# First adaLN stage rebalanced: the row scaling of x moves from the Vector to the Scalar engine, and the eight first modulation units are re-split between Vector and Tensor engines

A Trainium2 kernel in raw Bass, reviewed for correctness before it was run.

## The reference

~~~python
import math
import jax, jax.numpy as jnp
from jax import lax
import numpy as np
D_MODEL = 1024
BATCH = 1
SEQ = 512
DEPTH = 1
CHUNK = 64
LOOKBACK_CHUNKS = 8
Q_BLOCK = 128
HEAD_DIM = 64
N_HEADS_A = 8
N_HEADS_B = 8
WIDTH_A = N_HEADS_A * HEAD_DIM
WIDTH_B = N_HEADS_B * HEAD_DIM
REL_CLIP = 128
N_IN = 3 * WIDTH_A + 3 * WIDTH_B + N_HEADS_B + 2 * D_MODEL
_SPLITS = list(np.cumsum([WIDTH_A, WIDTH_A, WIDTH_A, WIDTH_B, WIDTH_B, WIDTH_B,
                          N_HEADS_B, D_MODEL])[:].astype(int))
N_EXPERTS = 64
TOP_K = 8
N_GROUPS = 8
TOPK_GROUPS = 4
EXPERT_FF = 256
SHARED_FF = 256
ROUTED_SCALE = 2.5
EXPERT_BLOCK = 256
EPS = 1e-6
NEG_INF = -1e30
kernel_name = "hybrid_chunked_fox_moe_adaln_trunk"
def rms_norm(x, g):
    xf = x.astype(jnp.float32)
    y = xf * lax.rsqrt(jnp.mean(xf * xf, axis=-1, keepdims=True) + EPS)
    return (y * g.astype(jnp.float32)).astype(x.dtype)
def modulate(h, shift, scale):
    return h * (1.0 + scale[:, None, :]) + shift[:, None, :]
def chunk_band_attention(q, k, v, rel_table):
    B, H, S, dh = q.shape
    n_chunks = S // CHUNK
    pad = LOOKBACK_CHUNKS * CHUNK
    band = pad + CHUNK
    k_pad = jnp.pad(k, ((0, 0), (0, 0), (pad, 0), (0, 0)))
    v_pad = jnp.pad(v, ((0, 0), (0, 0), (pad, 0), (0, 0)))
    qi = jnp.arange(CHUNK)[:, None]
    kj = jnp.arange(band)[None, :]
    rel = qi + pad - kj
    bias = rel_table[:, jnp.clip(rel, -REL_CLIP, REL_CLIP) + REL_CLIP]
    bias = bias.astype(jnp.float32)
    scale = 1.0 / math.sqrt(dh)
    def one_chunk(n):
        start = n * CHUNK
        qn = lax.dynamic_slice_in_dim(q, start, CHUNK, axis=2)
        kn = lax.dynamic_slice_in_dim(k_pad, start, band, axis=2)
        vn = lax.dynamic_slice_in_dim(v_pad, start, band, axis=2)
        s = jnp.einsum('bhqd,bhkd->bhqk', qn, kn).astype(jnp.float32) * scale + bias
        valid = (start - pad + kj) >= 0
        p = jax.nn.softmax(jnp.where(valid, s, NEG_INF), axis=-1)
        return jnp.einsum('bhqk,bhkd->bhqd', p.astype(vn.dtype), vn)
    out = lax.map(one_chunk, jnp.arange(n_chunks))
    return out.transpose(1, 2, 0, 3, 4).reshape(B, H, S, dh)
def forgetting_attention(q, k, v, log_f):
    B, H, S, dh = q.shape
    cum = jnp.cumsum(log_f, axis=-1)
    scale = 1.0 / math.sqrt(dh)
    kpos = jnp.arange(S)[None, :]
    def one_block(i):
        start = i * Q_BLOCK
        qb = lax.dynamic_slice_in_dim(q, start, Q_BLOCK, axis=2)
        cq = lax.dynamic_slice_in_dim(cum, start, Q_BLOCK, axis=2)
        s = jnp.einsum('bhqd,bhkd->bhqk', qb, k).astype(jnp.float32) * scale
        s = s + cq[..., :, None] - cum[..., None, :]
        causal = kpos <= (start + jnp.arange(Q_BLOCK))[:, None]
        p = jax.nn.softmax(jnp.where(causal, s, NEG_INF), axis=-1)
        return jnp.einsum('bhqk,bhkd->bhqd', p.astype(v.dtype), v)
    out = lax.map(one_block, jnp.arange(S // Q_BLOCK))
    return out.transpose(1, 2, 0, 3, 4).reshape(B, H, S, dh)
def hybrid_mixer(h, w_in, b_fgate, qn_a, kn_a, qn_b, kn_b, rel_table, w_proj_a, w_proj_b, w_out):
    B, S, _ = h.shape
    z = h @ w_in
    qa, ka, va, qb, kb, vb, f_raw, ga, gb = jnp.split(z, _SPLITS, axis=-1)
    def heads(u):
        return u.reshape(B, S, -1, HEAD_DIM)
    def to_bhsd(u):
        return u.transpose(0, 2, 1, 3)
    qa = to_bhsd(rms_norm(heads(qa), qn_a))
    ka = to_bhsd(rms_norm(heads(ka), kn_a))
    qb = to_bhsd(rms_norm(heads(qb), qn_b))
    kb = to_bhsd(rms_norm(heads(kb), kn_b))
    ya = chunk_band_attention(qa, ka, to_bhsd(heads(va)), rel_table)
    log_f = jax.nn.log_sigmoid((f_raw + b_fgate).astype(jnp.float32)).transpose(0, 2, 1)
    yb = forgetting_attention(qb, kb, to_bhsd(heads(vb)), log_f)
    def merge_heads(y):
        return y.transpose(0, 2, 1, 3).reshape(B, S, -1)
    ua = merge_heads(ya) @ w_proj_a
    ub = merge_heads(yb) @ w_proj_b
    m = jax.nn.sigmoid(ga) * ua + jax.nn.sigmoid(gb) * ub
    return m @ w_out
def swiglu(t, wg, wu, wd):
    return (jax.nn.silu(t @ wg) * (t @ wu)) @ wd
def routed_experts(t, idx, w, wg, wu, wd):
    T, D = t.shape
    K = idx.shape[1]
    E = wg.shape[0]
    A = T * K
    G = EXPERT_BLOCK
    n_blocks = (A + G - 1) // G + E
    P = n_blocks * G
    flat_e = idx.reshape(-1)
    flat_tok = jnp.repeat(jnp.arange(T, dtype=jnp.int32), K)
    flat_w = w.reshape(-1)
    order = jnp.argsort(flat_e)
    se, stok, sw = flat_e[order], flat_tok[order], flat_w[order]
    counts = jnp.bincount(flat_e, length=E)
    starts = jnp.cumsum(counts) - counts
    padded = ((counts + G - 1) // G) * G
    pends = jnp.cumsum(padded)
    pstarts = pends - padded
    dest = pstarts[se] + (jnp.arange(A) - starts[se])
    buf_tok = jnp.full((P,), T, jnp.int32).at[dest].set(stok)
    buf_w = jnp.zeros((P,), flat_w.dtype).at[dest].set(sw)
    block_e = jnp.minimum(jnp.searchsorted(pends, jnp.arange(n_blocks) * G, side='right'), E - 1)
    t_pad = jnp.concatenate([t, jnp.zeros((1, D), t.dtype)], axis=0)
    def one_block(args):
        tok, e = args
        xb = t_pad[tok]
        return swiglu(xb, wg[e], wu[e], wd[e])
    out = lax.map(one_block, (buf_tok.reshape(n_blocks, G), block_e)).reshape(P, D)
    out = out * buf_w[:, None].astype(out.dtype)
    y = jnp.zeros((T + 1, D), out.dtype).at[buf_tok].add(out)[:T]
    return y.astype(t.dtype)
def moe_ffn(h, w_router, router_bias, wg, wu, wd, wgs, wus, wds):
    B, S, D = h.shape
    t = h.reshape(-1, D)
    T = t.shape[0]
    scores = jax.nn.sigmoid((t @ w_router).astype(jnp.float32))
    biased = scores + router_bias.astype(jnp.float32)
    per_group = N_EXPERTS // N_GROUPS
    grp = lax.top_k(biased.reshape(T, N_GROUPS, per_group), 2)[0].sum(-1)
    gidx = lax.top_k(grp, TOPK_GROUPS)[1]
    gmask = jnp.any(jnp.arange(N_GROUPS)[None, None, :] == gidx[:, :, None], axis=1)
    emask = jnp.repeat(gmask, per_group, axis=1)
    _, idx = lax.top_k(jnp.where(emask, biased, -jnp.inf), TOP_K)
    wsel = jnp.take_along_axis(scores, idx, axis=-1)
    wsel = wsel / jnp.sum(wsel, axis=-1, keepdims=True) * ROUTED_SCALE
    routed = routed_experts(t, idx, wsel, wg, wu, wd)
    shared = swiglu(t, wgs, wus, wds)
    return (routed + shared).reshape(B, S, D)
def setup_inputs(seed: int = 0) -> dict:
    key = jax.random.key(seed)
    ks = jax.random.split(key, 24)
    f32 = jnp.float32
    def nrm(k, shape, scale):
        return jax.random.normal(k, shape, f32) * scale
    L, D = DEPTH, D_MODEL
    return {
        "x": nrm(ks[0], (BATCH, SEQ, D), 1.0),
        "c": nrm(ks[1], (BATCH, D), 1.0),
        "ada_w": nrm(ks[2], (L, D, 6 * D), 0.5 * D ** -0.5),
        "ada_b": nrm(ks[3], (L, 6 * D), 0.02),
        "mix_norm_g": 1.0 + nrm(ks[4], (L, D), 0.05),
        "w_in": nrm(ks[5], (L, D, N_IN), D ** -0.5),
        "b_fgate": jax.random.uniform(ks[6], (L, N_HEADS_B), f32, 1.0, 4.0),
        "qn_a": 1.0 + nrm(ks[7], (L, HEAD_DIM), 0.05),
        "kn_a": 1.0 + nrm(ks[8], (L, HEAD_DIM), 0.05),
        "qn_b": 1.0 + nrm(ks[9], (L, HEAD_DIM), 0.05),
        "kn_b": 1.0 + nrm(ks[10], (L, HEAD_DIM), 0.05),
        "rel_bias": nrm(ks[11], (L, N_HEADS_A, 2 * REL_CLIP + 1), 0.5),
        "w_proj_a": nrm(ks[12], (L, WIDTH_A, D), WIDTH_A ** -0.5),
        "w_proj_b": nrm(ks[13], (L, WIDTH_B, D), WIDTH_B ** -0.5),
        "w_out": nrm(ks[14], (L, D, D), D ** -0.5),
        "ffn_norm_g": 1.0 + nrm(ks[15], (L, D), 0.05),
        "w_router": nrm(ks[16], (L, D, N_EXPERTS), D ** -0.5),
        "router_bias": nrm(ks[17], (L, N_EXPERTS), 0.01),
        "w_gate_e": nrm(ks[18], (L, N_EXPERTS, D, EXPERT_FF), D ** -0.5),
        "w_up_e": nrm(ks[19], (L, N_EXPERTS, D, EXPERT_FF), D ** -0.5),
        "w_down_e": nrm(ks[20], (L, N_EXPERTS, EXPERT_FF, D), EXPERT_FF ** -0.5),
        "w_gate_s": nrm(ks[21], (L, D, SHARED_FF), D ** -0.5),
        "w_up_s": nrm(ks[22], (L, D, SHARED_FF), D ** -0.5),
        "w_down_s": nrm(ks[23], (L, SHARED_FF, D), SHARED_FF ** -0.5),
    }
def reference(x, c, ada_w, ada_b, mix_norm_g, w_in, b_fgate, qn_a, kn_a, qn_b, kn_b, rel_bias,
              w_proj_a, w_proj_b, w_out, ffn_norm_g, w_router, router_bias,
              w_gate_e, w_up_e, w_down_e, w_gate_s, w_up_s, w_down_s):
    c_act = jax.nn.silu(c)
    for l in range(DEPTH):
        mod = c_act @ ada_w[l] + ada_b[l]
        sh1, sc1, g1, sh2, sc2, g2 = jnp.split(mod, 6, axis=-1)
        h = modulate(rms_norm(x, mix_norm_g[l]), sh1, sc1)
        x = x + g1[:, None, :] * hybrid_mixer(h, w_in[l], b_fgate[l], qn_a[l], kn_a[l], qn_b[l],
                                              kn_b[l], rel_bias[l], w_proj_a[l], w_proj_b[l],
                                              w_out[l])
        h = modulate(rms_norm(x, ffn_norm_g[l]), sh2, sc2)
        x = x + g2[:, None, :] * moe_ffn(h, w_router[l], router_bias[l], w_gate_e[l], w_up_e[l],
                                         w_down_e[l], w_gate_s[l], w_up_s[l], w_down_s[l])
    return x
_drawn_inputs = setup_inputs
def setup_inputs(seed=0):
    import zlib
    import numpy as np
    out = dict(_drawn_inputs(seed))
    spreads = {}
    factors = {'mix_norm_g': 3.594,
     'qn_a': 7.682,
     'kn_a': 8.0,
     'qn_b': 7.954,
     'kn_b': 6.779,
     'rel_bias': 2.778}
    for name, (base, spread) in spreads.items():
        noise = np.random.default_rng([zlib.crc32(name.encode()), seed]).standard_normal(out[name].shape)
        drawn = base * np.exp(spread * noise) if base else spread * noise
        out[name] = __import__('jax').numpy.asarray(drawn.astype(out[name].dtype))
    for name, factor in factors.items():
        out[name] = (out[name] * factor).astype(out[name].dtype)
    return out
~~~

## The kernel before

This version passed the check below.

Parts that the change does not touch are left out, as marked.

~~~python
import contextlib
import numpy as np
import concourse.bass as bass
from concourse import mybir
P = 128
D = 1024
S = 512
DH = 64
HA = 8
NH = 16
NT = S // P
KD = D // P
E = 64
NG = 8
TOPG = 4
TOPK = 8
F = 256
EPS = 1e-6
ROUTED_SCALE = 2.5
REL = 128
NTAB = 2 * REL + 1
EXT = 640
N_ADA = 6 * D
HC = 256
SEG = 512
DA = DH + 2
NBLK = 64 + 36
NEXT = NBLK - E
MAXPAIRS = 48
NEG = -1e30
NOROW = 8192.0
NOTOK = 1024.0
T_HI, T_LO, R_HI, R_LO, W_1, W_2, W_3, NCOL = range(8)
SLN = 4
C_ID, C_TEX, C_TIN, C_ONE, C_SLOT = 0, 128, 256, 384, 512
C_TOKG, C_TOKR, C_M, C_E, C_LOW, C_SC, C_NEG1 = 640, 644, 648, 684, 685, 749, 757
C_TOK3 = 757 + 128
C_N = C_TOK3 + 12
def constants():
    c = np.zeros((P, C_N), np.float32)
    p = np.arange(P)[:, None]
    f = np.arange(P)[None, :]
    c[:, C_ID:C_ID + P] = p == f
    c[:, C_TEX:C_TEX + P] = p < f
    c[:, C_TIN:C_TIN + P] = p <= f
    c[:, C_ONE:C_ONE + P] = 1.0
    c[:, C_SLOT:C_SLOT + P] = f + 1
    token = p + P * np.arange(NT)[None]
    c[:, C_TOKR:C_TOKR + NT] = token % 8 * TOPK
    c[:, C_TOK3 + T_HI:C_TOK3 + 12:3] = token // 8 * 8 - NOTOK
    c[:, C_TOK3 + T_LO:C_TOK3 + 12:3] = token % 8
    c[:, C_TOK3 + R_HI:C_TOK3 + 12:3] = token // 8 * 8 * TOPK - NOROW
    c[:, C_M:C_M + NEXT] = np.arange(NEXT)[None]
    c[:, C_E:C_E + 1] = p
    c[:, C_LOW:C_LOW + 64] = (np.arange(8)[None, :] < np.arange(8)[:, None]).reshape(1, 64)
    c[:, C_SC:C_SC + 3] = [EPS, DH * EPS, 1.0]
    c[:, C_NEG1:C_NEG1 + P] = -1.0
# ... lines 58 to 62 left out
def build(nc, a):
    f32, i32, bf16 = mybir.dt.float32, mybir.dt.int32, mybir.dt.bfloat16
    ALU, ACT, AX = mybir.AluOpType, mybir.ActivationFunctionType, mybir.AxisListType
    st = contextlib.ExitStack()
    with st:
        def sb(name, shape, dt=f32):
            return st.enter_context(nc.sbuf_tensor(name, shape, dt))
        def sem(name):
            return st.enter_context(nc.semaphore(name))
        h2_dram = nc.dram_tensor("h2_rows", (S, D), f32).ap()
        routed_dram = nc.dram_tensor("routed_rows", (S * TOPK, D), f32).ap()
        ext_dram = nc.dram_tensor("bias_rows", (HA, P, EXT), f32).ap()
        cst = sb("cst", [P, C_N])
        X = sb("X", [P, NT, D])
        MOD = sb("MOD", [P, 4, D])
        R_HT = sb("R_HT", [P, 4096])
        R_Z = sb("R_Z", [P, 12288])
        R_G = sb("R_G", [P, 8192])
        R_W = sb("R_W", [P, 8192])
        R_T = sb("R_T", [P, 4608])
        R_S = sb("R_S", [P, 3616])
        R_A = sb("R_A", [P, 1024])
        HT = R_HT[:, :].rearrange("p (k s) -> p k s", k=KD)
        Z = R_Z[:, :].rearrange("p (r t n) -> p r t n", r=3, t=NT)
        G = R_G[:, :].rearrange("p (r t n) -> p r t n", r=2, t=NT)
        WR = R_W[:, :].rearrange("p (b k n) -> p b k n", b=2, k=KD)
        AD = R_T[:, 0:4096].rearrange("p (b k n) -> p b k n", b=2, k=KD)
        AF = [R_Z[:, 2048 * u:2048 * (u + 1)].rearrange("p (k n) -> p k n", k=KD) for u in range(6)]\
            + [AD[:, 0], AD[:, 1]]
        ROWS = R_A[0:32, 0:P]
        ACC = R_A[:, :].rearrange("p (b n) -> p b n", b=4)
        HROW = R_S[:, 0:2048].rearrange("p (b n) -> p b n", b=2)
        JUNK = R_S[:, 2048:3072]
        SQT = R_S[:, 0:2048].rearrange("p (t n) -> p t n", t=NT)
        GN = R_G[:, 0:1024]
        QKT = R_HT[0:DA, 0:2048].rearrange("p (b r s) -> p b r s", b=2, r=2)
        PTS = R_HT[:, 2048:3328]
        TB = R_A[:, :].rearrange("p (b s) -> p b s", b=2)
        T4 = R_T[:, :].rearrange("p (h s) -> p h s", h=9)
        PB = R_S[:, 0:2560].rearrange("p (b s) -> p b s", b=2)
        QS = R_S[:, 2560:3616].rearrange("p (b r t d) -> p b r t d", b=2, r=2, t=NT)
        YT = R_T[:, 0:4096].rearrange("p (k s) -> p k s", k=KD)
        WPA = R_W[:, 0:4096].rearrange("p (k n) -> p k n", k=4)
        WPB = R_W[:, 4096:8192].rearrange("p (k n) -> p k n", k=4)
        MT = HT
        WO = R_Z[:, 0:8192].rearrange("p (k n) -> p k n", k=KD)
        H2T = YT
        WSGU = R_W[:, 0:4096].rearrange("p (k n) -> p k n", k=KD)
        WSD = R_W[:, 4096:6144].rearrange("p (k n) -> p k n", k=2)
        WRT = R_W[:, 6144:6656].rearrange("p (k n) -> p k n", k=KD)
        SILS = R_S[:, 1024:2048].rearrange("p (t n) -> p t n", t=NT)
        ACTS = R_S[:, 2048:3072].rearrange("p (t n) -> p t n", t=NT)
        RX = R_HT[:, 0:1400].bitcast(bf16).rearrange("p (j t c) -> p j t c", j=NBLK, t=NT)
        PM = R_HT[:, 1400:1800].rearrange("p (j t) -> p j t", j=NBLK)
# ... lines 117 to 120 left out
        GT = R_HT[:, 3336:3592].rearrange("p (t g u) -> p t g u", t=NT, g=NG)
        GE = R_HT[:, 3592:3848].rearrange("p (t g u) -> p t g u", t=NT, g=NG)
        SCT = R_A[0:E, 0:512]
        Q1T, WTT, RVT = R_A[0:E, 0:512], R_A[0:E, 512:1024], R_S[0:E, 3072:3584]
        WX = R_Z[:, :].rearrange("p (b n) -> p b n", b=2)
        WGU = [WX[:, b, 0:4096].rearrange("p (k n) -> p k n", k=KD) for b in range(2)]
        WDN = [WX[:, b, 4096:6144].rearrange("p (k n) -> p k n", k=2) for b in range(2)]
        XG = R_G[:, 0:2048].rearrange("p (b n) -> p b n", b=2)
        XT = R_G[:, 2048:4096].rearrange("p (b k s) -> p b k s", b=2, k=KD)
        SIL = R_G[:, 4096:4608].rearrange("p (b n) -> p b n", b=2)
        AR = R_G[:, 4608:5120].rearrange("p (b n) -> p b n", b=2)
        AT = R_G[:, 5120:5632].rearrange("p (b k s) -> p b k s", b=2, k=2)
        OB = R_G[:, 5632:7680].rearrange("p (b n) -> p b n", b=2)
        AH = R_S[:, 0:512].bitcast(bf16).rearrange("p (b t s) -> p b t s", b=2, t=NT)
        FB = [R_W[:, :], R_Z[:, 0:8192], R_G[:, :], R_W[:, :]]
        cact = sb("cact", [P, KD])
        gcol = sb("gcol", [P, 3, KD])
        mcol = sb("mcol", [P, 2, KD])
        ssx = sb("ssx", [P, 12])
        QKG = sb("QKG", [P, 2, 2, DH])
        RQ = sb("RQ", [P, 2, NT, NH])
# ... lines 142 to 145 left out
        WF = sb("WF", [P, KD, HA])
        FZ = sb("FZ", [P, 4, NT, HA])
        CUM = sb("CUM", [P, 2, NT, NH])
        mx = sb("mx", [P, 2, 2, NT])
        sm = sb("sm", [P, 2, 2, NT])
        gs = sb("gs", [P, 5, 32])
        ws = sb("ws", [P, 2, NT])
        V8 = sb("V8", [P, NT, 8])
        ob = sb("ob", [E, 8])
        OH = sb("OH", [E, 3, NEXT])
        etab = sb("etab_sb", [1, NBLK], i32)
        nover = sb("nover", [1, 1], i32)
        slx = sb("slx", [P, 8, 3])
        slc = sb("slc", [P, NCOL])
        wres = R_A[:, 768:1024].rearrange("p (t e) -> p t e", t=NT)
        wxr = sb("wxr", [P, NT, NEXT])
        gidx = [sb(f"gidx{b}", [P, 1], i32) for b in range(2)]
        ridx = [sb(f"ridx{b}", [P, 1], i32) for b in range(2)]
        PS = st.enter_context(nc.psum_tensor("PS", [P, 8, 512], f32))
        ident = cst[:, C_ID:C_ID + P]
        ones = cst[:, C_ONE:C_ONE + P]
        s_cst, s_rows, s_gn, s_qkg, s_small, s_tab = map(sem, (
            "cst_loaded", "rows_loaded", "gain_loaded", "qk_gains_loaded", "small_loaded", "table_loaded"))
        s_x = [sem(f"x_loaded{t}") for t in range(NT)]
        s_af = [sem(f"first_ada_loaded{u}") for u in range(8)]
        s_rowst, s_ada1, s_mcol, s_hm = map(sem, ("rows_turned", "first_ada_done", "mod_columns_ready", "h_ready"))
        s_modb, s_wf, s_ext, s_extw, s_t4, s_t4c = map(sem, (
            "mod_bias_loaded", "wf_loaded", "ext_built", "ext_written", "bias_tiles_loaded", "causal_loaded"))
        s_ada = [sem(f"ada_loaded{b}") for b in range(2)]
        s_w = [sem(f"w_in_loaded{b}") for b in range(2)]
        s_cact, s_acc, s_ones, s_madd, s_mod2 = map(sem, (
            "c_act_ready", "ada_sums_ready", "ada_spread", "mod_added", "mod2_ready"))
        s_ssx, s_hrow, s_xpose, s_ht = map(sem, ("x_root_ready", "h_row_ready", "h_transposed", "ht_ready"))
        s_f, s_e, s_lf, s_cum, s_cumr = map(sem, ("f_done", "softplus_part", "log_f_ready", "cum_done", "cum_ready"))
        s_proj, s_zfree, s_ss, s_root, s_norm = map(sem, (
            "proj_done", "proj_evacuated", "qk_squares_ready", "qk_roots_ready", "qk_normed"))
        s_t4m, s_stage, s_tb, s_tq, s_qkev, s_s, s_sred, s_nmx, s_exp = map(sem, (
            "bias_masked", "qk_staged", "bias_staged", "qk_transposed", "qkt_ready", "scores_done",
            "scores_taken", "negmax_ready", "probs_ready"))
        s_pt, s_ptd, s_pta, s_pv, s_y = map(sem, (
            "probs_transposed", "pt_ready_dve", "pt_ready_act", "pv_done", "y_ready"))
        s_yt, s_yted, s_ytea, s_wp, s_u, s_m, s_mt, s_mte, s_wo, s_o, s_x2 = map(sem, (
            "y_transposed", "yt_ready_dve", "yt_ready_act", "w_proj_loaded", "u_done", "m_ready",
            "m_transposed", "mt_ready", "w_out_loaded", "out_done", "x2_ready"))
        s_ss2, s_h2, s_h2t, s_h2te, s_ws, s_rt, s_sct, s_sc = map(sem, (
            "x2_root_ready", "h2_row_ready", "h2_transposed", "h2t_ready", "shared_loaded",
# ... lines 192 to 219 left out
            eng.wait_ge(s, value)
        class Chain:
            def __init__(self, eng, s):
                self.eng, self.s, self.base, self.n = eng, s, 0, 0
            def __call__(self, ins):
                self.n += 1
                ins.then_inc(self.s, 1)
                self.eng.wait_ge(self.s, self.base + self.n)
            def enter(self, i, first, per):
                if not isinstance(i, int):
                    self.saved = self.base + self.n
                    self.base, self.n = self.saved + (i - first) * per, 0
                    self.per = per
                else:
                    self.saved = None
            def leave(self, count):
                if self.saved is not None:
                    assert self.n == self.per, self.n
                    self.base, self.n = self.saved + count * self.per, 0
        w_in, ada_w = a["w_in"], a["ada_w"]
        BY_DVE, BY_PE = (0, 2, 4, 6, 7), (1, 3, 5)
        ADA_COLS = ([HC * u for u in range(8)]
                    + [3 * D + HC * u for u in range(8)]
                    + [2 * D + HC * u for u in range(4)] + [5 * D + HC * u for u in range(4)])
        W_COLS = []
        for r in range(3):
            W_COLS += [(0 * 3 + r) * SEG, (1 * 3 + r) * SEG]
        W_COLS += [6 * SEG + HA + SEG * n for n in range(4)]
        def settle(eng):
            eng.sem_inc(s_idle, 1)
        def bc(ap, shape):
            return ap.to_broadcast(shape)
        @block.sync
        def _(sp):
            for row, src in ((0, a["c"]), (8, a["mix_norm_g"]), (16, a["ada_b"][0:2 * D])):
                src = src.rearrange("o (k p) -> (o k) p", p=P) if row == 0 else src.rearrange("(k p) -> k p", p=P)
                sp.dma_start(ROWS[row:row + src.shape[0], :], src).then_inc(s_rows, 16)
            sp.dma_start(cst[:, :], a["consts"]).then_inc(s_cst, 16)
            for t in range(NT):
                sp.dma_start(X[:, t, :], a["x"][P * t:P * (t + 1), :]).then_inc(s_x[t], 16)
            def ada_step(u):
                return ada_w[:, ADA_COLS[u]:ADA_COLS[u] + HC].rearrange("(k p) n -> p k n", p=P)
            def load_ada(u):
                sp.wait_ge(s_acc, u - 4)
                sp.dma_start(AD[:, u % 2], ada_step(u)).then_inc(s_ada[u % 2], 16)
            def load_w(c):
                if c >= 2:
                    sp.wait_ge(s_proj, 4 * (c - 1))
                sp.dma_start(WR[:, c % 2], w_in[:, W_COLS[c]:W_COLS[c] + SEG].rearrange(
                    "(k p) n -> p k n", p=P)).then_inc(s_w[c % 2], 16)
            for u in range(8):
                sp.dma_start(AF[u], ada_step(u)).then_inc(s_af[u], 16)
            load_w(0)
            sp.dma_start(WF[:, :, :], w_in[:, 6 * SEG:6 * SEG + HA].rearrange(
                "(k p) n -> p k n", p=P)).then_inc(s_wf, 16)
            load_ada(8)
            load_ada(9)
            load_w(1)
            for n, at in enumerate((3 * D, 4 * D, 2 * D, 5 * D)):
                sp.dma_start(MOD[:, n, :], a["ada_b"][at:at + D].rearrange("(o d) -> o d", o=1)
                             .to_broadcast([P, D])).then_inc(s_modb, 16)
            sp.dma_start(GN, a["ffn_norm_g"].rearrange("(o d) -> o d", o=1).to_broadcast([P, D])).then_inc(s_gn, 16)
            for g in range(4):
                for u in range(8 + 4 * g, 12 + 4 * g):
                    if u >= 10:
                        load_ada(u)
                load_w(2 + g)
            sp.wait_ge(s_acc, 21)
            sp.wait_ge(s_extw, 16)
            sp.dma_start(T4[:, 0:HA, :], bass.AP(ext_dram.tensor, P - 1, [[EXT - 1, P], [P * EXT, HA], [1, S]]))\
                .then_inc(s_t4, 16)
            sp.dma_start(T4[:, HA, :], a["causal"]).then_inc(s_t4c, 16)
            for c in range(6, 10):
                load_w(c)
            sp.wait_ge(s_proj, 36)
            sp.dma_start(WPA, a["w_proj_a"].rearrange("(k p) n -> p k n", p=P)).then_inc(s_wp, 16)
            sp.wait_ge(s_proj, 40)
            sp.dma_start(WPB, a["w_proj_b"].rearrange("(k p) n -> p k n", p=P)).then_inc(s_wp, 16)
            sp.wait_ge(s_yt, 8)
            sp.dma_start(WO, a["w_out"].rearrange("(k p) n -> p k n", p=P)).then_inc(s_wo, 16)
            sp.wait_ge(s_u, 8)
            sp.dma_start(WRT, a["w_router"].rearrange("(k p) n -> p k n", p=P)).then_inc(s_ws, 16)
            sp.dma_start(WSGU[:, :, 0:F], a["w_gate_s"].rearrange("(k p) n -> p k n", p=P)).then_inc(s_ws, 16)
            sp.dma_start(WSGU[:, :, F:2 * F], a["w_up_s"].rearrange("(k p) n -> p k n", p=P)).then_inc(s_ws, 16)
            sp.dma_start(WSD, a["w_down_s"].rearrange("(k p) n -> p k n", p=P)).then_inc(s_ws, 16)
            for t in range(NT):
                sp.wait_ge(s_h2, t + 1)
                sp.dma_start(h2_dram[P * t:P * (t + 1), :], HROW[:, t % 2]).then_inc(s_hb[t % 2], 16)
            def load_expert(j, b, e):
                need(sp, s_gu, j - 1)
# ... lines 310 to 337 left out
        def _(pool):
# ... lines 339 to 387 left out
            def gather(j, b):
# ... lines 389 to 391 left out
                pool.indirect_dma_start(
                    out=XG[:, b, :], out_offset=None, in_=h2_dram,
                    in_offset=bass.IndirectOffsetOnAxis(ap=gidx[b][:, 0:1], axis=0),
                    bounds_check=S - 1, oob_is_err=False).then_inc(s_gat[b], 16)
            def scatter(j, b):
# ... lines 397 to 400 left out
                pool.indirect_dma_start(
                    out=routed_dram, out_offset=bass.IndirectOffsetOnAxis(ap=ridx[b][:, 0:1], axis=0),
                    in_=OB[:, b, :], in_offset=None,
                    bounds_check=S * TOPK - 1, oob_is_err=False).then_inc(s_scat[b], 16)
            for j in range(4):
# ... lines 406 to 419 left out
        def _(act):
            link = Chain(act, s_ach)
            act.wait_ge(s_rowst, 1)
            act.activation(cact[:, :], PS[:, 5, 0:KD], ACT.Silu).then_inc(s_cact, 1)
            act.activation(gcol[:, :, :], PS[:, 5, KD:4 * KD].rearrange("p (r k) -> p r k", r=3), ACT.Copy)\
                .then_inc(s_cact, 1)
            for t in range(NT):
                act.wait_ge(s_x[t], 16)
                link(act.activation(JUNK, X[:, t, :], ACT.Square, accum_out=ssx[:, t:t + 1]))
            act.activation(ssx[:, 4:8], ssx[:, 0:4], ACT.Sqrt, scale=1.0 / D, bias=cst[:, C_SC:C_SC + 1])\
                .then_inc(s_ssx, 1)
            act.dma_start(tabr[:, :], a["rel_bias"]).then_inc(s_tab, 16)
            for n, g in enumerate(("qn_a", "qn_b", "kn_a", "kn_b")):
                act.dma_start(QKG[:, n // 2, n % 2, :], a[g].rearrange("(o d) -> o d", o=1).to_broadcast([P, DH]))\
                    .then_inc(s_qkg, 16)
            act.dma_start(bfg[:, :], a["b_fgate"].rearrange("(o d) -> o d", o=1).to_broadcast([P, HA]))\
                .then_inc(s_small, 16)
            act.dma_start(rbias[:, :], a["router_bias"].rearrange("(o d) -> o d", o=1).to_broadcast([P, E]))\
                .then_inc(s_small, 16)
            act.dma_start(etab[:, :], a["etab"]).then_inc(s_etab, 16)
            for n in range(8):
                act.wait_ge(s_xpose, n + 1)
                act.activation(HT[:, 4 * (n % 2):4 * (n % 2) + 4, P * (n // 2):P * (n // 2) + P],
                               PS[:, 6 + n % 2, :].rearrange("p (k s) -> p k s", k=4), ACT.Copy).then_inc(s_ht, 1)
            act.wait_ge(s_mcol, 1)
            act.wait_ge(s_ht, 8)
            for k in range(5, KD):
                act.activation(HT[:, k, :], HT[:, k, :], ACT.Identity, scale=mcol[:, 1, k:k + 1],
                               bias=mcol[:, 0, k:k + 1]).then_inc(s_hm, 1)
            act.sem_inc(s_zfree, 4)
            def take_qkv(r, half):
                for t in range(NT):
                    act.wait_ge(s_proj, 8 * r + 4 * half + t + 1)
                    act.activation(Z[:, bass.ds(r, 1), t, SEG * half:SEG * (half + 1)].rearrange("p o n -> p (o n)"),
                                   PS[:, t, :], ACT.Copy).then_inc(s_zfree, 1)
            take_qkv(0, 0)
            act.wait_ge(s_e, 1)
            link(act.activation(FZ[:, 2], FZ[:, 1], ACT.Exp))
            act.activation(FZ[:, 3], FZ[:, 2], ACT.Ln, bias=cst[:, C_SC + 2:C_SC + 3]).then_inc(s_e, 1)
            take_qkv(0, 1)
            with act.Fori(1, 3) as r:
                for half in range(2):
                    take_qkv(r, half)
            act.wait_ge(s_ss, 4)
            act.activation(RQ[:, 0], RQ[:, 0], ACT.Sqrt, bias=cst[:, C_SC + 1:C_SC + 2]).then_inc(s_root, 1)
            act.activation(RQ[:, 1], RQ[:, 1], ACT.Sqrt, scale=1.0 / DH, bias=cst[:, C_SC:C_SC + 1]).then_inc(s_root, 1)
            act.wait_ge(s_mod2, 1)
            act.wait_ge(s_extw, 16)
# ... lines 468 to 473 left out
            def take_qkt(h, b):
                need(act, s_s, 3 * (h - 1))
                for r in range(2):
                    act.wait_ge(s_tq, 2 * h + 1 + r)
                    act.activation(QKT[:, b, r, :], PS[0:DA, 4 + r, :], ACT.Copy).then_inc(s_qkev, 1)
            def exps(h, b):
                act.wait_ge(s_nmx, h + 1)
# ... lines 481 to 485 left out
            def take_pt3(h):
                act.wait_ge(s_pt, 4 * h + 4)
                act.activation(PTS[:, 768:1280], PS[:, 7, :], ACT.Copy).then_inc(s_pta, 1)
            take_qkt(0, 0)
            take_qkt(1, 1)
# ... lines 491 to 509 left out
            for t in range(NT):
                act.wait_ge(s_yt, 2 * t + 2)
                act.activation(YT[:, 4:8, P * t:P * t + P],
                               PS[:, 5 + 2 * (t % 2), :].rearrange("p (k s) -> p k s", k=4), ACT.Copy).then_inc(s_ytea, 1)
            for n in range(8):
                t = n // 2
                act.wait_ge(s_mt, n + 1)
                act.activation(MT[:, 4 * (n % 2):4 * (n % 2) + 4, P * t:P * t + P],
                               PS[:, 4 + n % 4, :].rearrange("p (k s) -> p k s", k=4), ACT.Copy).then_inc(s_mte, 1)
            def take_h2t(t):
                for n in range(2 * t, 2 * t + 2):
                    act.wait_ge(s_h2t, n + 1)
                    act.activation(H2T[:, 4 * (n % 2):4 * (n % 2) + 4, P * t:P * t + P],
                                   PS[:, 4 + n % 4, :].rearrange("p (k s) -> p k s", k=4), ACT.Copy).then_inc(s_h2te, 1)
            for t in range(NT):
                act.wait_ge(s_x2, 2 * t + 2)
                link(act.activation(G[:, 0, t, :], X[:, t, :], ACT.Square, accum_out=ssx[:, t:t + 1]))
                act.activation(ssx[:, 4 + t:5 + t], ssx[:, t:t + 1], ACT.Sqrt, scale=1.0 / D,
                               bias=cst[:, C_SC:C_SC + 1]).then_inc(s_ss2, 1)
                if t:
# ... lines 530 to 538 left out
            for t in range(NT):
                act.wait_ge(s_sat, t + 1)
                need(act, s_sdn, 2 * (t - 1))
                act.activation(AT[:, t % 2], PS[:, 6, 0:F].rearrange("p (k s) -> p k s", k=2), ACT.Copy)\
                    .then_inc(s_sate, 1)
            def take_xt(j, b):
                act.wait_ge(s_xt, j + 1)
                need(act, s_gu, j - 1)
                act.activation(XT[:, b, 4:8, :], PS[:, 5, :].rearrange("p (k s) -> p k s", k=4), ACT.Copy)\
                    .then_inc(s_xta, 1)
            def silu(j, b):
# ... lines 550 to 552 left out
            def take_at(j, b):
                act.wait_ge(s_at, j + 1)
                need(act, s_dn, 2 * (j - 1))
                act.activation(AT[:, b], PS[:, 6, 0:F].rearrange("p (k s) -> p k s", k=2), ACT.Copy)\
                    .then_inc(s_ate, 1)
            def take_o(i, j, b):
                act.wait_ge(s_dn, 2 * j + 2)
                need(act, s_scat[b], 16 * i)
                act.activation(OB[:, b, 512:1024], PS[:, 3, :], ACT.Copy,
                               scale=slx[:, bass.ds(j % 8, 1), 2:3].rearrange("p o c -> p (o c)")).then_inc(s_oea, 1)
            take_xt(0, 0)
            take_xt(1, 1)
# ... lines 565 to 582 left out
        def _(dve):
            link = Chain(dve, s_dch)
            def ada_sum(u):
                src = AF[u] if u < 8 else AD[:, u % 2]
                acc = ACC[:, (BY_DVE.index(u) if u < 8 else u) % 4]
                if u < 8:
                    dve.wait_ge(s_af[u], 16)
                    need(dve, s_ada1, BY_DVE.index(u) - 3)
                else:
                    dve.wait_ge(s_ada[u % 2], 16 * (u // 2 - 3))
                    need(dve, s_ones, u - 11)
                link(dve.tensor_scalar(acc, src[:, 0], cact[:, 0:1], None, ALU.mult))
                for k in range(1, KD):
                    ins = dve.scalar_tensor_tensor(acc, src[:, k], cact[:, k:k + 1], acc, ALU.mult, ALU.add)
                    if k < KD - 1:
                        link(ins)
                ins.then_inc(s_acc, 1)
            def mod_add(u, at):
                dve.tensor_tensor(MOD[:, at // D, at % D:at % D + HC], MOD[:, at // D, at % D:at % D + HC],
                                  PS[:, 4 + (u % 4) // 2, HC * (u % 2):HC * (u % 2) + HC], ALU.add).then_inc(s_madd, 1)
            dve.wait_ge(s_ssx, 1)
            link(dve.reciprocal(ssx[:, 8:12], ssx[:, 4:8]))
            for t in range(NT):
                if t >= 2:
                    dve.wait_ge(s_xpose, 2 * t - 2)
                dve.tensor_scalar(HROW[:, t % 2], X[:, t, :], ssx[:, 8 + t:9 + t], None, ALU.mult).then_inc(s_hrow, 1)
                if t == 1:
                    dve.wait_ge(s_cact, 2)
                    ada_sum(0)
            for u in BY_DVE[1:]:
                ada_sum(u)
            dve.wait_ge(s_ada1, 8)
            link(dve.tensor_tensor(mcol[:, :, :], PS[:, 4, 0:2 * KD].rearrange("p (r k) -> p r k", r=2),
                                   gcol[:, 1:3, :], ALU.add))
            dve.scalar_tensor_tensor(mcol[:, 1, :], mcol[:, 1, :], 1.0, gcol[:, 0, :], ALU.add, ALU.mult)\
                .then_inc(s_mcol, 1)
            dve.wait_ge(s_mcol, 1)
            dve.wait_ge(s_ht, 8)
            for k in range(5):
                dve.tensor_scalar(HT[:, k, :], HT[:, k, :], mcol[:, 1, k:k + 1], mcol[:, 0, k:k + 1],
                                  ALU.mult, ALU.add).then_inc(s_hm, 1)
            def log_forget():
                dve.wait_ge(s_f, 1)
                dve.wait_ge(s_small, 32)
                link(dve.tensor_tensor(FZ[:, 0], PS[:, 6, 0:32].rearrange("p (t h) -> p t h", t=NT),
                                       bc(bfg[:, :].unsqueeze(1), [P, NT, HA]), ALU.add))
                link(dve.tensor_scalar(FZ[:, 1], FZ[:, 0], -1.0, None, ALU.mult))
                dve.tensor_tensor(FZ[:, 1], FZ[:, 0], FZ[:, 1], ALU.min).then_inc(s_e, 1)
                dve.wait_ge(s_e, 2)
                link(dve.tensor_scalar(FZ[:, 0], FZ[:, 0], 0.0, None, ALU.min))
                dve.tensor_tensor(FZ[:, 0], FZ[:, 0], FZ[:, 3], ALU.subtract).then_inc(s_lf, 1)
            for g in range(4):
                for u in range(8 + 4 * g, 12 + 4 * g):
                    ada_sum(u)
                if g == 0:
                    log_forget()
# ... lines 639 to 652 left out
            dve.tensor_copy(CUM[:, 0, :, HA:NH], cps).then_inc(s_cumr, 1)
            dve.tensor_scalar(CUM[:, 1, :, HA:NH], cps, -1.0, None, ALU.mult).then_inc(s_cumr, 1)
            dve.wait_ge(s_qkg, 64)
            def qk(r, half):
# ... lines 657 to 665 left out
            dve.wait_ge(s_root, 2)
            link(dve.reciprocal(RQ[:, :, :, :].rearrange("p r t h -> p (r t h)"),
                                RQ[:, :, :, :].rearrange("p r t h -> p (r t h)")))
            for r in range(2):
# ... lines 670 to 674 left out
            def take_scores(h, b):
                dve.wait_ge(s_tb, h + 1)
                need(dve, s_pt, 4 * (h - 1))
                for g, tiles in enumerate(((0, 2), (1,), (3,))):
                    dve.wait_ge(s_s, 3 * h + g + 1)
                    settle(dve)
                    for n, i in enumerate(tiles):
                        w, at = P * (i + 1), P * (i * (i + 1) // 2)
                        src = P if i == 2 else 0
                        ins = dve.tensor_tensor_reduce(
                            out=PB[:, b, at:at + w], in0=PS[:, g, src:src + w], in1=TB[:, b, S - w:S],
                            scale=1.0, scalar=-3e38, op0=ALU.add, op1=ALU.max, accum_out=mx[:, b, 0, i:i + 1])
                    ins.then_inc(s_sred, 1)
                dve.wait_ge(s_sred, 3 * h + 3)
                dve.tensor_scalar(mx[:, b, 1, :], mx[:, b, 0, :], -1.0, None, ALU.mult).then_inc(s_nmx, 1)
            def take_pt(h, i):
                dve.wait_ge(s_pt, 4 * h + i + 1)
                at = P * (i * (i + 1) // 2)
                dve.tensor_copy(PTS[:, at:at + P * (i + 1)], PS[:, 6 + i % 2, 0:P * (i + 1)]).then_inc(s_ptd, 1)
            def take_y(h, b):
                dve.wait_ge(s_exp, 4 * h + 4)
                link(dve.reciprocal(sm[:, b, 1, :], sm[:, b, 0, :]))
                dve.wait_ge(s_pv, 4 * h + 4)
                dve.tensor_tensor(Z[:, 0, :, bass.ds(h * DH, DH)],
# ... lines 699 to 730 left out
            def h2_rows(t):
                dve.wait_ge(s_ss2, t + 1)
                link(dve.reciprocal(ssx[:, 8 + t:9 + t], ssx[:, 4 + t:5 + t]))
                if t >= 2:
                    dve.wait_ge(s_h2t, 2 * t - 2)
                    dve.wait_ge(s_hb[t % 2], 16)
                link(dve.scalar_tensor_tensor(HROW[:, t % 2], X[:, t, :], ssx[:, 8 + t:9 + t], MOD[:, 1, :],
                                              ALU.mult, ALU.mult))
                dve.tensor_tensor(HROW[:, t % 2], HROW[:, t % 2], MOD[:, 0, :], ALU.add).then_inc(s_h2, 1)
            for n in range(8):
                t, cols = n // 2, slice(512 * (n % 2), 512 * (n % 2) + 512)
# ... lines 742 to 763 left out
            link(dve.tensor_reduce(cnt, GT, AX.X, ALU.add))
            link(dve.tensor_scalar(gm, cnt, float(TOPG) - 0.5, None, ALU.is_lt))
            link(dve.tensor_scalar(ng, gm, -NEG, NEG, ALU.mult, ALU.add))
            for t in range(NT):
# ... lines 768 to 772 left out
                link(dve.match_replace(RP[:, t, :], V8[:, t, :], MB[:, t, :], -3e38))
            dve.tensor_scalar(SEL, RP, -2e38, None, ALU.is_lt).then_inc(s_sel, 1)
            dve.wait_ge(s_sel, 1)
            link(dve.tensor_tensor(WT, SC, SEL, ALU.mult))
            link(dve.tensor_reduce(ws[:, 0, :], WT, AX.X, ALU.add))
            link(dve.reciprocal(ws[:, 1, :], ws[:, 0, :]))
            link(dve.tensor_tensor(WT, WT, bc(ws[:, 1, :].unsqueeze(2), [P, NT, E]), ALU.mult))
            link(dve.tensor_scalar(WT, WT, ROUTED_SCALE, None, ALU.mult))
            for t in range(NT):
                link(dve.tensor_tensor_scan(RV[:, t, :], cst[:, C_ONE:C_ONE + E], SEL[:, t, :], 0.0, ALU.mult, ALU.add))
# ... lines 783 to 787 left out
            dve.sem_inc(s_q1, 1)
            link(dve.tensor_scalar(ob[:, 0:1], PS[0:E, 4, 256:257], float(P) + 0.5, None, ALU.is_gt))
            link(dve.tensor_scalar(ob[:, 1:2], PS[0:E, 4, 256:257], 2.0 * P + 0.5, None, ALU.is_gt))
            link(dve.tensor_scalar(ob[:, 2:3], PS[0:E, 4, 256:257], 3.0 * P + 0.5, None, ALU.is_gt))
            link(dve.tensor_tensor(ob[:, 3:4], ob[:, 0:1], ob[:, 1:2], ALU.add))
            dve.tensor_tensor(ob[:, 3:4], ob[:, 3:4], ob[:, 2:3], ALU.add).then_inc(s_ob, 1)
# ... lines 794 to 811 left out
            link(dve.tensor_tensor(ob[:, 5:6], ob[:, 4:5], ob[:, 3:4], ALU.subtract))
            link(dve.tensor_scalar(OH[:, 0, :], m36, ob[:, 5:6], None, ALU.is_ge))
            link(dve.scalar_tensor_tensor(OH[:, 0, :], m36, ob[:, 4:5], OH[:, 0, :], ALU.is_lt, ALU.mult))
            link(dve.tensor_scalar(OH[:, 1, :], m36, ob[:, 5:6], 1.0, ALU.subtract, ALU.add))
# ... lines 816 to 865 left out
            def take_o(i, j, b):
# ... lines 867 to 871 left out
                dve.tensor_scalar(OB[:, b, 0:512], PS[:, 2, :],
                                  slx[:, bass.ds(j % 8, 1), 2:3].rearrange("p o c -> p (o c)"), None,
                                  ALU.mult).then_inc(s_oed, 1)
            dve.wait_ge(s_tabs, 1)
# ... lines 876 to 916 left out
        def _(pe):
# ... lines 918 to 930 left out
            def turn_row(t):
                pe.wait_ge(s_hrow, t + 1)
                for half in range(2):
                    need(pe, s_ht, 2 * t - 1 + half)
                    turn(6 + half, HROW[:, t % 2, 512 * half:512 * half + 512], s_xpose)
            def ada_by_feature(u):
                if u in BY_PE:
                    pe.wait_ge(s_cact, 1)
                    pe.wait_ge(s_af[u], 16)
                else:
                    pe.wait_ge(s_acc, BY_DVE.index(u) + 1)
                for half in range(2):
                    out, cols = PS[:, 4, 2 * u + half:2 * u + half + 1], slice(P * half, P * half + P)
                    if u in BY_PE:
                        for k in range(KD):
                            ins = mm(out, AF[u][:, k, cols], cact[:, k:k + 1], start=k == 0, stop=k == KD - 1)
                    else:
                        ins = mm(out, ACC[:, BY_DVE.index(u) % 4, cols], ones[:, 0:1], start=True, stop=True)
                ins.then_inc(s_ada1, 1)
            turn_row(0)
# ... lines 951 to 957 left out
            def forget():
                pe.wait_ge(s_wf, 16)
                for t in range(NT):
                    for k in range(KD):
                        ins = mm(PS[:, 6, HA * t:HA * t + HA], HT[:, k, P * t:P * t + P], WF[:, k, :],
                                 start=k == 0, stop=k == KD - 1)
                ins.then_inc(s_f, 1)
            def project(i, b):
                pe.wait_ge(s_w[b], 16 * (i + 1))
                for t in range(NT):
                    pe.wait_ge(s_zfree, 8 * i + 4 * b + t + 1)
                    for k in range(KD):
                        ins = mm(PS[:, t, :], HT[:, k, P * t:P * t + P], WR[:, b, k, :],
                                 start=k == 0, stop=k == KD - 1)
                    ins.then_inc(s_proj, 1)
            for i in range(2):
                for b in range(2):
                    project(i, b)
                    if i == 0 and b == 0:
                        forget()
                    pe.wait_ge(s_acc, 9 + 4 * (2 * i + b))
                    need(pe, s_madd, 4 * (2 * i + b))
                    spread(range(8 + 4 * (2 * i + b), 12 + 4 * (2 * i + b)))
            pe.wait_ge(s_lf, 1)
            for t in range(NT):
                for j in range(t + 1):
                    ins = mm(PS[:, 7, HA * t:HA * t + HA], cst[:, C_TIN:C_TIN + P] if j == t else ones,
                             FZ[:, 0, j, :], start=j == 0, stop=j == t)
            ins.then_inc(s_cum, 1)
            with pe.Fori(2, 5) as i:
                for b in range(2):
                    project(i, b)
            def turn_qk(h, b):
                pe.wait_ge(s_stage, 4 * h + 4)
                for r in range(2):
                    need(pe, s_qkev, 2 * h - 1 + r)
                    for t in range(NT):
                        ins = pe.transpose(PS[0:DA, 4 + r, P * t:P * t + P], QS[:, b, r, t, :], ident)
                    ins.then_inc(s_tq, 1)
            def scores(h, b):
                pe.wait_ge(s_qkev, 2 * h + 2)
# ... lines 999 to 1094 left out
            def turn_h2(t):
                pe.wait_ge(s_h2, t + 1)
                for half in range(2):
                    need(pe, s_h2te, 2 * t + half - 3)
                    turn(4 + (2 * t + half) % 4, HROW[:, t % 2, 512 * half:512 * half + 512], s_h2t)
            for n in range(8):
                t, half = n // 2, n % 2
# ... lines 1102 to 1244 left out
_INS = ["x", "c", "ada_w", "ada_b", "mix_norm_g", "w_in", "b_fgate", "qn_a", "kn_a", "qn_b", "kn_b", "rel_bias",
        "w_proj_a", "w_proj_b", "w_out", "ffn_norm_g", "w_router", "router_bias", "w_gate_e", "w_up_e", "w_down_e",
        "w_gate_s", "w_up_s", "w_down_s"]
def kernel(**inputs):
# ... lines 1249 to 1252 left out
    def give(name, array):
        arrays[name] = array
        aps[name] = nc.dram_tensor(name, array.shape, mybir.dt.from_np(array.dtype), kind="ExternalInput").ap()
# ... lines 1256 to 1260 left out
    aps["out"] = nc.dram_tensor("out", (S, D), mybir.dt.float32, kind="ExternalOutput").ap()
# ... lines 1262 to 1265 left out
~~~

## The change

The Vector engine is the busiest engine in the opening phase, so the scaling of x by its reciprocal root moves to the Scalar engine as a Copy activation with a per-partition scale. The new semaphore `s_rx` hands the reciprocals over. The time freed on the Vector engine lets it take six of the first eight ada_w units instead of five, leaving units 1 and 4 to direct matmuls. The thresholds on `s_acc` in `load_ada`, before the T4 load and before each spread move up by one to match the extra sum.

~~~diff
--- before.py
+++ after.py
@@ -167,8 +167,9 @@
         s_cst, s_rows, s_gn, s_qkg, s_small, s_tab = map(sem, (
             "cst_loaded", "rows_loaded", "gain_loaded", "qk_gains_loaded", "small_loaded", "table_loaded"))
         s_x = [sem(f"x_loaded{t}") for t in range(NT)]
         s_af = [sem(f"first_ada_loaded{u}") for u in range(8)]
+        s_rx = sem("x_reciprocals_ready")
         s_rowst, s_ada1, s_mcol, s_hm = map(sem, ("rows_turned", "first_ada_done", "mod_columns_ready", "h_ready"))
         s_modb, s_wf, s_ext, s_extw, s_t4, s_t4c = map(sem, (
             "mod_bias_loaded", "wf_loaded", "ext_built", "ext_written", "bias_tiles_loaded", "causal_loaded"))
         s_ada = [sem(f"ada_loaded{b}") for b in range(2)]
@@ -236,9 +237,9 @@
                 if self.saved is not None:
                     assert self.n == self.per, self.n
                     self.base, self.n = self.saved + count * self.per, 0
         w_in, ada_w = a["w_in"], a["ada_w"]
-        BY_DVE, BY_PE = (0, 2, 4, 6, 7), (1, 3, 5)
+        BY_DVE, BY_PE = (0, 2, 3, 5, 6, 7), (1, 4)
         ADA_COLS = ([HC * u for u in range(8)]
                     + [3 * D + HC * u for u in range(8)]
                     + [2 * D + HC * u for u in range(4)] + [5 * D + HC * u for u in range(4)])
         W_COLS = []
@@ -259,9 +260,9 @@
                 sp.dma_start(X[:, t, :], a["x"][P * t:P * (t + 1), :]).then_inc(s_x[t], 16)
             def ada_step(u):
                 return ada_w[:, ADA_COLS[u]:ADA_COLS[u] + HC].rearrange("(k p) n -> p k n", p=P)
             def load_ada(u):
-                sp.wait_ge(s_acc, u - 4)
+                sp.wait_ge(s_acc, u - 3)
                 sp.dma_start(AD[:, u % 2], ada_step(u)).then_inc(s_ada[u % 2], 16)
             def load_w(c):
                 if c >= 2:
                     sp.wait_ge(s_proj, 4 * (c - 1))
@@ -283,9 +284,9 @@
                 for u in range(8 + 4 * g, 12 + 4 * g):
                     if u >= 10:
                         load_ada(u)
                 load_w(2 + g)
-            sp.wait_ge(s_acc, 21)
+            sp.wait_ge(s_acc, 22)
             sp.wait_ge(s_extw, 16)
             sp.dma_start(T4[:, 0:HA, :], bass.AP(ext_dram.tensor, P - 1, [[EXT - 1, P], [P * EXT, HA], [1, S]]))\
                 .then_inc(s_t4, 16)
             sp.dma_start(T4[:, HA, :], a["causal"]).then_inc(s_t4c, 16)
@@ -436,10 +437,19 @@
                 .then_inc(s_small, 16)
             act.dma_start(rbias[:, :], a["router_bias"].rearrange("(o d) -> o d", o=1).to_broadcast([P, E]))\
                 .then_inc(s_small, 16)
             act.dma_start(etab[:, :], a["etab"]).then_inc(s_etab, 16)
+            act.wait_ge(s_rx, 1)
+            def x_row(t):
+                if t >= 2:
+                    act.wait_ge(s_xpose, 2 * t - 2)
+                act.activation(HROW[:, t % 2], X[:, t, :], ACT.Copy, scale=ssx[:, 8 + t:9 + t]).then_inc(s_hrow, 1)
+            x_row(0)
+            x_row(1)
             for n in range(8):
                 act.wait_ge(s_xpose, n + 1)
+                if n in (2, 4):
+                    x_row(n // 2 + 1)
                 act.activation(HT[:, 4 * (n % 2):4 * (n % 2) + 4, P * (n // 2):P * (n // 2) + P],
                                PS[:, 6 + n % 2, :].rearrange("p (k s) -> p k s", k=4), ACT.Copy).then_inc(s_ht, 1)
             act.wait_ge(s_mcol, 1)
             act.wait_ge(s_ht, 8)
@@ -600,17 +610,11 @@
             def mod_add(u, at):
                 dve.tensor_tensor(MOD[:, at // D, at % D:at % D + HC], MOD[:, at // D, at % D:at % D + HC],
                                   PS[:, 4 + (u % 4) // 2, HC * (u % 2):HC * (u % 2) + HC], ALU.add).then_inc(s_madd, 1)
             dve.wait_ge(s_ssx, 1)
-            link(dve.reciprocal(ssx[:, 8:12], ssx[:, 4:8]))
-            for t in range(NT):
-                if t >= 2:
-                    dve.wait_ge(s_xpose, 2 * t - 2)
-                dve.tensor_scalar(HROW[:, t % 2], X[:, t, :], ssx[:, 8 + t:9 + t], None, ALU.mult).then_inc(s_hrow, 1)
-                if t == 1:
-                    dve.wait_ge(s_cact, 2)
-                    ada_sum(0)
-            for u in BY_DVE[1:]:
+            dve.reciprocal(ssx[:, 8:12], ssx[:, 4:8]).then_inc(s_rx, 1)
+            dve.wait_ge(s_cact, 2)
+            for u in BY_DVE:
                 ada_sum(u)
             dve.wait_ge(s_ada1, 8)
             link(dve.tensor_tensor(mcol[:, :, :], PS[:, 4, 0:2 * KD].rearrange("p (r k) -> p r k", r=2),
                                    gcol[:, 1:3, :], ALU.add))
@@ -974,9 +978,9 @@
                 for b in range(2):
                     project(i, b)
                     if i == 0 and b == 0:
                         forget()
-                    pe.wait_ge(s_acc, 9 + 4 * (2 * i + b))
+                    pe.wait_ge(s_acc, 10 + 4 * (2 * i + b))
                     need(pe, s_madd, 4 * (2 * i + b))
                     spread(range(8 + 4 * (2 * i + b), 12 + 4 * (2 * i + b)))
             pe.wait_ge(s_lf, 1)
             for t in range(NT):
~~~

## The check

The check is the build for the chip, then a run in the instruction-level simulator with its race detector on. The run must end, and the outputs must be finite and agree with the reference within bounds. The ways it can end:

A. it passes
B. a data race: two accesses to the same memory (SBUF, PSUM or DRAM) that nothing orders, a PSUM bank conflict among them
C. a semaphore race: a wait that different increments can meet, or an increment or clear that is not ordered with a wait and can change what the wait sees
D. deadlock or hang: instructions wait on each other for ever, whether the build finds the cycle, the simulator stops, or the run times out
E. NaN or inf turns up in an output or on the way
F. wrong values: finite, but they differ from the reference by more than the check allows
G. a read of memory that was never written or still holds another tile's data, or an access out of bounds
H. the build refuses the kernel: no space, an operand or instruction that the hardware rules do not allow, or a check of the builder such as low-precision accumulation
I. the chip stops the program with an error

## The review, before the run

**Count of `s_acc`.** The first stage now gives six increments: units 0, 2, 3, 5, 6, 7.
- `load_ada(8)` overwrites AF[6] and waits for 5, which is unit 6. `load_ada(9)` waits for 6, which is unit 7. `load_ada(10)` waits for 7, which is unit 8.
- The spread of group g waits for 10+4g, which is unit 11+4g. The T4 load waits for 22 = 6+16.
- All visible thresholds are right.

**Row scaling on ACT.**
- The reciprocal increments `s_rx`, and ACT waits for 1 before reading `ssx[:, 8:12]`. ACT itself waited for every `s_x[t]`.
- `x_row(2)` reuses HROW slot 0 after `s_xpose` 3, and `x_row(3)` reuses slot 1 after 5. The turns of the earlier rows end at 2 and 4.
- For progress, turn 5 needs `s_hrow` 3 and `s_ht` 3, both given at n=2. Turn 7 needs `s_hrow` 4 and `s_ht` 5, given at n=4. No cycle appears.
- Banks 6 and 7 remain guarded by `need(pe, s_ht, 2 * t - 1 + half)`.
- Later DVE writes to R_S, X and ssx follow `s_ht` 8, which follows the turns and so the ACT rows.
- Copy with a pointer scale is already used in `take_o`.

**Other reuse.**
- ROWS lies under ACC slot 0. `dve.wait_ge(s_cact, 2)` still precedes every sum, and ACT raises it after `s_rowst`.
- AF[0] to AF[5] lie under Z. The projections that lead to a Z write depend on the modulated h, which follows `s_ada1` 8.
- Units 8 to 11 reuse all ACC slots after `dve.wait_ge(s_ada1, 8)`.
- mcol columns `2*u+half` do not depend on the split.

**Least trusted place: the ACC ring inside the first eight units.**
- `acc = ACC[:, (BY_DVE.index(u) if u < 8 else u) % 4]` has four slots. The guard is `need(dve, s_ada1, BY_DVE.index(u) - 3)`.
- `s_ada1` is incremented by `ada_by_feature` for every unit, including PE-only units that read no ACC slot.
- Before the change there were five DVE units, so only index 4 reused a slot. It reused unit 0's slot 0 and waited for 1. That holds if PE handles unit 0 first, as the earlier pass suggests.
- Now unit 6 has index 4, reuses slot 0 and waits for 1, which is still good.
- Unit 7 has index 5 and reuses slot 1, last holding unit 2. It waits for only `s_ada1` ≥ 2.
- The PE loop is in left-out lines. The branch `if u in BY_PE` inside `ada_by_feature` and the loads in order 0 to 7 point to units in natural order.
- In that order the count reaches 2 after units 0 and 1. Unit 2's matmuls from ACC slot 1 raise it to 3.
- The first `tensor_scalar` of unit 7 may then overwrite slot 1 while PE still has to read it for unit 2. The DMA wait `s_af[7]` does not order PE, and `s_acc` runs from DVE to PE only.
- The guard would have to be 3. In a typical run PE is probably further ahead and the numbers may be right, but a race detector needs an ordering edge.
- If the hidden loop instead takes DVE units first, 2 means units 0 and 2, and the guard is enough.

**Numerics.** The sums change only in fp32 order, and the scaling is the same fp32 product. Routing flips are unlikely.

**Remaining doubt.** A hidden wait on `s_acc` in the pool code, if any, would be one short. The new semaphore adds one to the count.

Chances: A 31, B 58, C 3, D 3, E 0.5, F 2.5, G 1, H 1, I 0.
Forecast: B.

## The result

The version failed with a data race.

~~~text
RaceCondition: Single-core race (core 0)
WRITE(R_A) without proper synchronization with prior op READ(R_A) which is PE instruction #52, but this WRITE is only synchronized with PE instructions through #51.
Prior Instruction I-2613 :  PE Matmult wait:S[ada_sums_ready]>=2 out=[dt.float32@PS_set+2052:[[4096, 128], [1, 1]]] in=[dt.float32@cst_set+384:[[897, 128], [1, 1]], dt.float32@R_A_set+256:[[1024, 128], [1, 128]]] start_tensor_calc=True stop_tensor_calc=True tile_size=(128, 128) tile_position=(0, 0) 
Current Instruction I-1273 : DVE TensorScalarPtr wait:S[first_ada_done]>=2 out=[dt.float32@R_A_set+256:[[1024, 128], [1, 256]]] in=[dt.float32@R_T_set+2048:[[4608, 128], [1, 256]], dt.float32@cact_set:[[8, 128], [1, 1]]] op0=AluOpType.mult reverse0=False op1=AluOpType.bypass reverse1=False apply_transpose=False is_tensor_scalar_addr=False is_scalar_tensor_tensor=False is_tensor_tensor_scan=False negate_second_output=False  update:S[dve_chain]++1
~~~

## The repair

A later version passed the same check. Against the failing version:

~~~diff
--- before.py
+++ after.py
@@ -591,19 +591,20 @@
                     blocks(i)
         @block.vector
         def _(dve):
             link = Chain(dve, s_dch)
             def ada_sum(u):
                 src = AF[u] if u < 8 else AD[:, u % 2]
                 acc = ACC[:, (BY_DVE.index(u) if u < 8 else u) % 4]
                 if u < 8:
                     dve.wait_ge(s_af[u], 16)
-                    need(dve, s_ada1, BY_DVE.index(u) - 3)
+                    if BY_DVE.index(u) >= 4:
+                        dve.wait_ge(s_ada1, BY_DVE[BY_DVE.index(u) - 4] + 1)
                 else:
                     dve.wait_ge(s_ada[u % 2], 16 * (u // 2 - 3))
                     need(dve, s_ones, u - 11)
                 link(dve.tensor_scalar(acc, src[:, 0], cact[:, 0:1], None, ALU.mult))
                 for k in range(1, KD):
                     ins = dve.scalar_tensor_tensor(acc, src[:, k], cact[:, k:k + 1], acc, ALU.mult, ALU.add)
                     if k < KD - 1:
                         link(ins)
                 ins.then_inc(s_acc, 1)
~~~

## Why

The fault lies in how the ring of four `ACC` slots meets the new unit split.

`BY_DVE, BY_PE = (0, 2, 3, 5, 6, 7), (1, 4)` gives the Vector engine six sums. Each sum takes its slot from its position in that tuple, by `acc = ACC[:, (BY_DVE.index(u) if u < 8 else u) % 4]`. Positions 0 to 5 therefore use slots 0, 1, 2, 3, 0, 1. Unit 6 reuses the slot of unit 0, and unit 7 reuses the slot of unit 2.

The guard is `need(dve, s_ada1, BY_DVE.index(u) - 3)`. It counts positions among the Vector engine's units. But `ins.then_inc(s_ada1, 1)` ends `ada_by_feature` for every unit, including those in `BY_PE`, which read no `ACC` slot. Position and count agree only for unit 0. Unit 7 waits for 5 - 3 = 2, although unit 2 brings the semaphore to 3 in the order 0, 1, 2.

The message matches this number by number.
- The prior read waits for `ada_sums_ready` of 2, which is position 1, unit 2. Its output offset 2052 is 4·512 + 4, bank 4, column 4, and `2 * u + half` is 4 for unit 2, first half. Its input `R_A_set+256` is slot 1.
- The write also starts at `R_A_set+256`, over 256 columns. It reads `R_T_set+2048`, which is `AD[:, 1]`, the buffer of unit 7. It is the first `tensor_scalar` of that sum, and it waits for `first_ada_done` of 2.
- The count of 2 covers PE instructions through #51. The read is #52.

Two units therefore come before unit 2 on PE. Nothing else in unit 7's sum orders it after that read. `s_af[7]` comes from a DMA, and `s_acc` is raised by the Vector engine itself.

The version before did not show this. Its five Vector units were 0, 2, 4, 6 and 7, so only unit 7 reused a slot. That slot had been unit 0's, and a wait for 1 was right. That was the one reuse the formula had to cover, and the sixth unit brought a second, for which it does not hold.

The repair replaces the guard by `dve.wait_ge(s_ada1, BY_DVE[BY_DVE.index(u) - 4] + 1)` for positions of 4 and more. It takes the number of the unit that last held the slot and adds one.
- For unit 6 this is 0 + 1 = 1, as before.
- For unit 7 it is 2 + 1 = 3, raised by the last of unit 2's matmuls, after both halves have read the slot.

This cures the fault, because it adds the missing edge from the reader to the next writer. The surrounding `if` only skips the first four positions, where the old guard's value was zero or less. The repair touches nothing else. The row scaling on the Scalar engine, `s_rx` and the raised `s_acc` thresholds stay as they were, and the repaired version passes with them.

The new guard still relies on PE taking the units in numeric order. The PE loop that calls `ada_by_feature` is left out above, but the message and the passing repair agree with that order. The evidence does not settle whether the overwrite would have changed values in the simulated run, since the detector reports a missing order and no values are shown.

## On a chip

It could do harm on a chip, since the missing wait is in the code: if the Vector engine got ahead, PE could read unit 7's sum, finished or not, for unit 2, and part or all of the shift of features 512 to 767 in the first modulation would be finite but wrong. The Trainium skill's overview page says the engines run independently and that unsynchronised access to the same memory is a real hazard. How often the timing would go that way is not shown.

## The review in hindsight

The review was right in both letter and place. The deciding step was to find the two Vector units that reuse a slot and compare each guard with what the semaphore counts: "It waits for only `s_ada1` ≥ 2", while unit 2's matmuls raise it to 3. It noticed that the `BY_PE` units also increment `s_ada1`, which is the root of the mismatch, and it named the value 3 that the repair uses.

It inferred the PE order from the visible body of `ada_by_feature` and the load order, and said what would follow under another order. The message agrees with the inference as far as unit 2, since two units come before it.

One remark had no support: "In a typical run PE is probably further ahead". No timing was worked out, and an ordering question does not depend on it. The parts found safe (the `s_acc` thresholds, the `x_row` handover, ROWS under slot 0) are consistent with the repaired version, which kept them and passed.

## What to carry to other kernels

When work is re-split between engines, recompute the reuse guard of every ring slot: name the last reader of the slot on each engine that reads it and the exact semaphore value that this reader raises. A threshold built from a position in one engine's list can be too low when the semaphore also counts the other engine's items, even if it happened to hold for the first reuse. Adding one item to a ring can create a second reuse that the old formula never had to cover. Raising the thresholds on the producer's semaphore does not repair those on the consumer's.
